# A change to a kernel

A Trainium2 kernel in Tile. Each change is traced through the code before it is run; then its result is given, and at the end why.

## The inputs

From the reference program:

~~~python
D_MODEL = 2048
BATCH = 1
SEQ = 256
DEPTH = 2
CHUNK = 64
Q_BLOCK = 128
D_MIX = D_MODEL
D_POOL = D_MIX // 2
D_DIFF = D_MIX - D_POOL
POOL_WINDOWS = (2, 4, 8, 16)
N_POOL_GROUPS = len(POOL_WINDOWS)
POOL_GROUP_DIM = D_POOL // N_POOL_GROUPS
DIFF_HEADS = 8
DIFF_V_DIM = D_DIFF // DIFF_HEADS
DIFF_QK_DIM = DIFF_V_DIM // 2
D_QK = DIFF_HEADS * 2 * DIFF_QK_DIM
D_IN = 2 * D_POOL + 2 * D_QK + 2 * D_DIFF
ROPE_THETA = 10000.0
EPS = 1e-6
NEG_INF = -1e30
kernel_name = "hybrid_pool_diffattn_sandwich_adaln"
_drawn_inputs = setup_inputs
def setup_inputs(seed: int = 0) -> dict:
    key = jax.random.key(seed)
    ks = jax.random.split(key, 20)
    f32 = jnp.float32
    nrm = lambda k, shape, s: jax.random.normal(k, shape, f32) * s
    x = jax.random.normal(ks[0], (BATCH, SEQ, D_MODEL), f32)
    c = jax.random.normal(ks[1], (BATCH, D_MODEL), f32)
    offset = jax.random.randint(ks[2], (BATCH, 1), 0, 8192, dtype=jnp.int32)
    positions = offset + jnp.arange(SEQ, dtype=jnp.int32)[None, :]
    return {
        "x": x,
        "c": c,
        "positions": positions,
        "w_ada": nrm(ks[3], (DEPTH, D_MODEL, 3 * D_MODEL), 0.1 * D_MODEL ** -0.5),
        "b_ada": nrm(ks[4], (DEPTH, 3 * D_MODEL), 0.01),
        "g_pre": 1.0 + nrm(ks[5], (DEPTH, D_MODEL), 0.02),
        "w_in": nrm(ks[6], (DEPTH, D_MODEL, D_IN), D_MODEL ** -0.5),
        "w_pool": nrm(ks[7], (DEPTH, N_POOL_GROUPS, POOL_GROUP_DIM, POOL_GROUP_DIM), POOL_GROUP_DIM ** -0.5),
        "pool_scale": 1.0 + nrm(ks[8], (DEPTH, D_POOL), 0.02),
        "lambda_q1": nrm(ks[9], (DEPTH, DIFF_QK_DIM), 0.1),
        "lambda_k1": nrm(ks[10], (DEPTH, DIFF_QK_DIM), 0.1),
        "lambda_q2": nrm(ks[11], (DEPTH, DIFF_QK_DIM), 0.1),
        "lambda_k2": nrm(ks[12], (DEPTH, DIFF_QK_DIM), 0.1),
        "subln_g": 1.0 + nrm(ks[13], (DEPTH, DIFF_V_DIM), 0.02),
        "w_out": nrm(ks[14], (DEPTH, D_MIX, D_MODEL), D_MIX ** -0.5),
        "g_post": 1.0 + nrm(ks[15], (DEPTH, D_MODEL), 0.02),
    }
def setup_inputs(seed=0):
    import zlib
    import numpy as np
    out = dict(_drawn_inputs(seed))
    spreads = {}
    factors = {'pool_scale': 3.661, 'lambda_q1': 3.883, 'subln_g': 3.893, 'g_post': 2.684}
    for name, (base, spread) in spreads.items():
        noise = np.random.default_rng([zlib.crc32(name.encode()), seed]).standard_normal(out[name].shape)
        drawn = base * np.exp(spread * noise) if base else spread * noise
        out[name] = __import__('jax').numpy.asarray(drawn.astype(out[name].dtype))
    for name, factor in factors.items():
        out[name] = (out[name] * factor).astype(out[name].dtype)
    return out
~~~

## The kernel

This version passes the check below.

~~~python
import math
from contextlib import ExitStack
import numpy as np
import concourse.bass as bass
import concourse.tile as tile
from concourse import mybir
from concourse._compat import with_exitstack
F32 = mybir.dt.float32
F32R = mybir.dt.float32r
BF16 = mybir.dt.bfloat16
I32 = mybir.dt.int32
AF = mybir.ActivationFunctionType
ALU = mybir.AluOpType
AX = mybir.AxisListType
PSUM = bass.MemoryType.PSUM
DEPTH = 2
S = 256
D = 2048
P = 128
NST = S // P
KT = D // P
NB = 512
H = 8
DQK = 64
HALF = 32
CHUNK = 64
WINDOWS = (2, 4, 8, 16)
EPS = 1e-6
NEG = -1e30
SCALE = 1.0 / math.sqrt(DQK)
LAM_INIT = [0.8 - 0.6 * math.exp(-0.3 * i) for i in range(DEPTH)]
INV_FREQ = (
    1.0, 0.7498942, 0.56234133, 0.4216965, 0.31622776, 0.23713736, 0.17782794, 0.13335215,
    0.1, 0.07498942, 0.056234129, 0.042169649, 0.031622775, 0.023713738, 0.017782794, 0.013335215,
    0.01, 0.0074989423, 0.0056234132, 0.0042169648, 0.0031622779, 0.0023713738, 0.0017782794, 0.0013335215,
    0.001, 0.00074989418, 0.00056234130, 0.00042169649, 0.00031622778, 0.00023713738, 0.00017782794, 0.00013335215,
)
U, GP, Q, K, V, GD = (0, 1), (2, 3), (4, 5), (6, 7), (8, 9), (10, 11)
def _pi_parts():
    hi, lo = 2 * math.pi, 2.4492935982947064e-16
    parts, rem = [], hi
    for _ in range(5):
        q = 2.0 ** (math.floor(math.log2(rem)) - 7)
        p = math.floor(rem / q) * q
        parts.append(p)
        rem -= p
    last = parts[:2] + [(hi - parts[0] - parts[1]) + lo]
    return parts, last
class Unit:
    def __init__(self, w, l, nb, k, first, last, more):
        self.w, self.l, self.nb, self.k = w, l, nb, k
        self.first, self.last, self.more = first, last, more
        self.extras = []
class Kern:
    def __init__(self, ctx, tc, a, out):
        self.tc, self.nc, self.a, self.out = tc, tc.nc, a, out
        pool = lambda name, bufs, **kw: ctx.enter_context(tc.tile_pool(name=name, bufs=bufs, **kw))
        self.cp = pool("cp", 1)
        self.sp = pool("sp", 2)
        self.zp = pool("zp", 12)
        self.hp = pool("hp", 9)
        self.rawp = pool("rawp", 4)
        self.wp = pool("wp", 3)
        self.adap = pool("adap", 3)
        self.tp = pool("tp", 4)
        self.pp = pool("pp", 2)
        self.accp = pool("accp", 4, space=PSUM)
        self.psp = pool("psp", 4, space=PSUM)
        self.dp = pool("dp", 2, space=bass.MemoryType.DRAM)
        self.n = 0
        self.live = 0
    def name(self, s):
        self.n += 1
        return f"{s}{self.n}"
    def t(self, pool, shape, tag, dt=F32, **kw):
        return pool.tile(shape, dt, tag=tag, name=self.name(tag), **kw)
    def ps(self):
        self.live += 1
        return self.t(self.psp, [P, 512], "ps")
    def setup(self):
        nc, a, cp = self.nc, self.a, self.cp
        c_row = [self.t(self.adap, [1, D // 2], "ada") for _ in range(2)]
        for i in range(2):
            nc.sync.dma_start(c_row[i], a["c"][:, i * D // 2 : (i + 1) * D // 2])
        self.pos_i = self.t(cp, [P, NST], "posi", I32)
        nc.sync.dma_start(self.pos_i, a["positions"])
        self.invf = self.t(cp, [P, HALF], "invf")
        nc.sync.dma_start(self.invf, a["invf"])
        self.cols = self.t(cp, [P, DEPTH, 80], "cols")
        nc.sync.dma_start(self.cols, a["cols"])
        self.ident = self.t(cp, [P, P], "ident")
        nc.sync.dma_start(self.ident, a["ident"])
        self.ones = self.t(cp, [1, P], "ones")
        nc.vector.memset(self.ones, 1.0)
        self.halfpi = self.t(cp, [P, 1], "halfpi")
        nc.vector.memset(self.halfpi, math.pi / 2)
        self.ind = self.t(cp, [1, P], "ind", BF16)
        nc.vector.memset(self.ind, 0.0)
        nc.vector.memset(self.ind[:, 0:CHUNK], 1.0)
        self.neg = self.t(cp, [1, CHUNK], "neg", BF16)
        nc.vector.memset(self.neg, NEG)
        self.sqj = self.t(cp, [P, NB], "sqj", BF16)
        self.load_x()
        self.cb = self.t(cp, [P, D], "cb")
        for j in range(4):
            b = self.ps()
            nc.tensor.matmul(b, self.ones, c_row[j // 2][0:1, (j % 2) * 512 : (j % 2 + 1) * 512], start=True, stop=True)
            nc.scalar.copy(self.cb[:, j * 512 : (j + 1) * 512], b)
            if j == 2:
                self.squares(0)
        self.live -= 4
        self.rope_angles()
        self.b1 = self.t(cp, [P, DEPTH, 32], "b1")
        nc.vector.tensor_scalar(self.b1, self.cols[:, :, 16:48], 1.0, None, op0=ALU.add)
        self.mod = [self.t(cp, [P, 2, 48], f"mod{l}") for l in range(DEPTH)]
        self.A = [self.t(cp, [P, KT], f"A{l}") for l in range(DEPTH)]
        self.B = [self.t(cp, [P, KT], f"B{l}") for l in range(DEPTH)]
    def load_x(self):
        self.x = [self.t(self.cp, [P, D], f"x{st}") for st in range(NST)]
        for st in range(NST):
            self.nc.sync.dma_start(self.x[st], self.a["x"][st * P : (st + 1) * P, :])
    def late_setup(self):
        nc, a, cp = self.nc, self.a, self.cp
        self.band = self.t(cp, [P, 4, 272], "band")
        nc.sync.dma_start(self.band, a["band"])
        lam = self.t(self.tp, [P, DEPTH, 4, DQK], "t2")
        nc.sync.dma_start(lam.rearrange("p l v d -> p (l v d)"), a["lam"].partition_broadcast(P))
        for _ in range(self.LAG):
            yield 0
        self.nlam = self.t(cp, [P, DEPTH], "nlam")
        prod = self.t(self.tp, [P, 2 * DEPTH, DQK], "t2")
        for l in range(DEPTH):
            for j in range(2):
                nc.vector.tensor_tensor(prod[:, 2 * l + j, :], lam[:, l, 2 * j, :], lam[:, l, 2 * j + 1, :], op=ALU.mult)
        dots = self.t(self.sp, [P, 2 * DEPTH], "lamdots")
        nc.vector.tensor_reduce(dots, prod, axis=AX.X, op=ALU.add)
        ex = self.t(self.sp, [P, DEPTH, 2], "lamexp")
        nc.scalar.activation(ex.rearrange("p l j -> p (l j)"), dots, AF.Exp)
        for l in range(DEPTH):
            nc.vector.scalar_tensor_tensor(
                self.nlam[:, l : l + 1], ex[:, l, 1:2], LAM_INIT[l], ex[:, l, 0:1], op0=ALU.subtract, op1=ALU.subtract
            )
    def rope_angles(self):
        nc, cp = self.nc, self.cp
        v = nc.vector
        W = NST * HALF
        ft, it = self.t(self.tp, [P, 5, W], "t2"), self.t(self.tp, [P, 2, W], "t2", I32)
        pos = self.t(cp, [P, NST], "posf")
        v.tensor_copy(pos, self.pos_i)
        ang, nf, nh, nl, mag = (ft[:, i, :] for i in range(5))
        ni, hi_i = it[:, 0, :], it[:, 1, :]
        for st in range(NST):
            v.tensor_scalar(ang[:, st * HALF : (st + 1) * HALF], self.invf, pos[:, st : st + 1], None, op0=ALU.mult)
        parts, last = _pi_parts()
        inv = 1.0 / (2 * math.pi)
        sh = 8192.0
        v.tensor_scalar(ni, ang, inv, None, op0=ALU.mult)
        v.tensor_copy(nf, ni)
        v.tensor_scalar(hi_i, nf, 1.0 / sh, None, op0=ALU.mult)
        v.tensor_copy(nh, hi_i)
        v.scalar_tensor_tensor(nl, nh, -sh, nf, op0=ALU.mult, op1=ALU.add)
        terms = [(41000.0 * sh * p, nh, sh * p) for p in parts] + [(sh / 2 * p, nl, p) for p in parts]
        terms.sort(key=lambda z: -z[0])
        for _, n, c in terms:
            v.scalar_tensor_tensor(ang, n, -c, ang, op0=ALU.mult, op1=ALU.add)
        v.tensor_scalar(ni, ang, inv, None, op0=ALU.mult)
        v.tensor_copy(nf, ni)
        for c in last:
            v.scalar_tensor_tensor(ang, nf, -c, ang, op0=ALU.mult, op1=ALU.add)
        v.scalar_tensor_tensor(mag, ang, -1.0, ang, op0=ALU.mult, op1=ALU.max)
        self.mag, self.ang = mag, ang
    def rope_sines(self):
        nc, cp = self.nc, self.cp
        mag, ang = self.mag, self.ang
        self.cos = [self.t(cp, [P, NST, HALF], f"cos{i}") for i in range(2)]
        self.sin = [self.t(cp, [P, NST, 2, HALF], f"sin{i}") for i in range(2)]
        cos, sin = self.cos[1], self.sin[1]
        nc.scalar.activation(cos.rearrange("p s d -> p (s d)"), mag, AF.Sin, bias=self.halfpi, scale=-1.0)
        a3 = ang.rearrange("p (s d) -> p s d", s=NST)
        nc.scalar.activation(sin[:, :, 1, :], a3, AF.Sin)
    def rope_tables(self):
        v, cos, sin = self.nc.vector, self.cos[1], self.sin[1]
        v.tensor_scalar(sin[:, :, 0, :], sin[:, :, 1, :], -1.0, None, op0=ALU.mult)
        v.tensor_scalar(self.cos[0], cos, SCALE, None, op0=ALU.mult)
        v.tensor_scalar(self.sin[0], sin, SCALE, None, op0=ALU.mult)
    def rsqrt(self, ss, n, mul, tag, eng):
        x = self.t(self.sp, [P, n], tag + "x")
        yi = self.t(self.sp, [P, n], tag + "y", I32)
        self.rsqrt_start(x, yi, ss, mul, eng)
        y = yi.bitcast(F32)
        h = self.t(self.sp, [P, n], tag + "h")
        for _ in range(3):
            if eng is self.nc.vector:
                eng.scalar_tensor_tensor(h, y, -0.5, y, op0=ALU.mult, op1=ALU.mult)
                eng.tensor_tensor(h, h, x, op=ALU.mult)
                eng.scalar_tensor_tensor(y, h, 1.5, y, op0=ALU.add, op1=ALU.mult)
            else:
                eng.tensor_tensor(h, y, y, op=ALU.mult)
                eng.tensor_tensor(h, h, x, op=ALU.mult)
                eng.tensor_scalar(h, h, -0.5, 1.5, op0=ALU.mult, op1=ALU.add)
                eng.tensor_tensor(y, y, h, op=ALU.mult)
        return y
    def rsqrt_start(self, x, yi, ss, mul, eng):
        v = self.nc.vector
        eng.tensor_scalar(x, ss, mul, EPS, op0=ALU.mult, op1=ALU.add)
        v.tensor_scalar(yi, x.bitcast(I32), 1, None, op0=ALU.logical_shift_right)
        v.tensor_scalar(yi, yi, -1, 0x5F3759DF, op0=ALU.mult, op1=ALU.add)
    def split(self, src, shape, hi_tag, lo_tag, pool):
        parts = [self.t(pool, shape, tag, F32R) for tag in (hi_tag, lo_tag)]
        self.split_into(*parts, src)
        return parts
    def split_into(self, hi, lo, src):
        self.nc.scalar.copy(hi, src)
        self.nc.vector.tensor_tensor(lo, src, hi.bitcast(F32), op=ALU.subtract)
    def ada_load(self, lead=False):
        if self.to_load:
            l, nt, i = self.to_load.pop(0)
            w = self.t(self.zp, [P, D // 2], "z") if lead else self.t(self.adap, [P, D // 2], "ada")
            self.nc.sync.dma_start(w, self.a["w_ada"][l, nt][:, i * D // 2 : (i + 1) * D // 2])
            self.loaded.append(w)
    def ada(self, l, nt, i, load=True):
        w = self.loaded.pop(0)
        self.nc.vector.scalar_tensor_tensor(
            w, w, 1.0, self.cb[:, i * D // 2 : (i + 1) * D // 2], op0=ALU.mult, op1=ALU.mult,
            accum_out=self.mod[l][:, i, nt : nt + 1],
        )
        if load:
            self.ada_load()
        if i and 16 <= nt < 32:
            self.ab(l, nt - 16)
            self.made[l] = nt - 15
            kp = (nt - 16) // 2
            if nt % 2 and l == self.l and kp not in self.begun:
                self.side.insert(0, self.begin_h(l, kp))
        if i and nt == 47:
            self.side.insert(0, self.gate(l))
    def ab(self, l, kt):
        v = self.nc.vector
        sl, m = slice(kt, kt + 1), self.mod[l]
        sc = slice(16 + kt, 17 + kt)
        v.scalar_tensor_tensor(self.A[l][:, sl], m[:, 0, sc], m[:, 1, sc], self.b1[:, l, sl], op0=ALU.add, op1=ALU.add)
        v.tensor_tensor(self.A[l][:, sl], self.A[l][:, sl], self.cols[:, l, 48 + kt : 49 + kt], op=ALU.mult)
        v.scalar_tensor_tensor(self.B[l][:, sl], m[:, 0, sl], m[:, 1, sl], self.cols[:, l, sl], op0=ALU.add, op1=ALU.add)
    def gate(self, l):
        nc = self.nc
        col = self.t(self.sp, [P, KT], "gcol")
        nc.vector.tensor_tensor(col, self.mod[l][:, 0, 32:48], self.mod[l][:, 1, 32:48], op=ALU.add)
        nc.vector.tensor_tensor(col, col, self.b1[:, l, 16:32], op=ALU.add)
        nc.vector.tensor_tensor(col, col, self.cols[:, l, 64:80], op=ALU.mult)
        yield 1
        b = self.ps()
        nc.tensor.transpose(b[0:KT, 0:P], col, self.ident)
        yield 0
        row = self.t(self.sp, [KT, P], "grow", bufs=1)
        nc.scalar.copy(row, b[0:KT, 0:P])
        self.live -= 1
        far = self.t(self.dp, [1, D], "gate")
        nc.sync.dma_start(far.rearrange("o (k p) -> (o k) p", p=P), row)
        while len(self.cat) < 4 or not self.pooled >= 4:
            yield 0
        self.G = self.t(self.cp, [P, D], "Gw")
        nc.sync.dma_start(self.G, far.partition_broadcast(P))
        self.G_made = True
    def squares(self, st):
        if st == 0:
            self.xss = self.t(self.sp, [P, NST, 4], "xss")
        for j in range(4):
            self.nc.scalar.activation(
                self.sqj, self.x[st][:, j * 512 : (j + 1) * 512], AF.Square, accum_out=self.xss[:, st, j : j + 1]
            )
    def pre_norm(self, eng):
        s1 = self.t(self.sp, [P, NST], "xs1")
        self.nc.vector.tensor_reduce(s1, self.xss, axis=AX.X, op=ALU.add)
        self.xr = self.rsqrt(s1, NST, 1.0 / D, "xr", eng)
        self.begun = set()
    def begin_h(self, l, kp, lead=False):
        self.begun.add(kp)
        return self.make_h(l, kp, lead)
    def make_h(self, l, kp, lead=False):
        nc = self.nc
        eng = nc.vector if lead else nc.gpsimd
        xn = self.t(self.tp, [P, NST, S], "t2")
        for st in range(NST):
            eng.tensor_scalar(xn[:, st, :], self.x[st][:, kp * S : (kp + 1) * S], self.xr[:, st : st + 1], None, op0=ALU.mult)
        yield 1
        b = self.ps()
        for i in range(2):
            for st in range(NST):
                nc.tensor.transpose(b[:, i * S + st * P : i * S + (st + 1) * P], xn[:, st, i * P : (i + 1) * P], self.ident)
        yield 0
        hf = self.t(self.tp, [P, 2, S], "hf", bufs=2)
        parts = [self.t(self.hp, [P, 2, S], tag, F32R) for tag in ("hhi", "hlo")]
        for i in range(2):
            kt = 2 * kp + i
            while kt >= self.made[l]:
                yield 0
            nc.scalar.activation(
                hf[:, i, :], b[:, i * S : (i + 1) * S], AF.Identity,
                bias=self.B[l][:, kt : kt + 1], scale=self.A[l][:, kt : kt + 1],
            )
            if lead:
                self.split_into(*(p[:, i, :] for p in parts), hf[:, i, :])
        self.live -= 1
        if not lead:
            self.split_into(*parts, hf)
        self.h[kp] = parts
    def load(self, u):
        u.raw = self.t(self.rawp, [P, 2, NB], "raw")
        self.nc.sync.dma_start(u.raw, self.a[u.w][u.l, u.nb][:, u.k : u.k + 2, :])
    def mm(self, u, acc, sts=range(NST)):
        nc = self.nc
        hi, lo = u.parts
        kw = {"skip_group_check": True} if u.more else {}
        lh, ll = (self.h if u.w == "w_in" else self.cat)[u.k // 2]
        for i in range(2):
            order = [(st, p) for st in sts for p in ((lh, hi), (lh, lo), (ll, hi))]
            if u is self.units[0]:
                order = [(st, p) for p in ((lh, hi), (ll, hi), (lh, lo)) for st in sts]
            f = u.first and i == 0 and not u.more
            e = u.last and i == 1
            seen = {st: 0 for st in sts}
            for st, (a, b) in order:
                seen[st] += 1
                nc.tensor.matmul(
                    acc[st], a[:, i, st * P : (st + 1) * P], b[:, i, :], start=f and seen[st] == 1, stop=e and seen[st] == 3, **kw
                )
    def accs(self):
        return [self.t(self.accp, [P, NB], "acc") for _ in range(NST)]
    DEEP, RAW, ADA = 2, 4, 3
    BANKS = 4
    TURN = 1
    LATE, LAG = 40, 6
    START = [1, 2]
    RATE = {(0, 0): 0.92, (0, 1): 0.8, (1, 0): 0.8, (1, 1): 1.0}
    ORDER = [Q[0], GD[0], K[0], GD[1], Q[1], GP[0], K[1], GP[1], V[0], U[0], U[1], V[1]]
    def plan(self):
        extras = []
        for l in range(DEPTH):
            for kt in range(KT):
                extras += [(l, nt, i) for nt in (kt, 16 + kt) for i in range(2)]
            extras += [(l, 32 + nt, i) for nt in range(KT) for i in range(2)]
        self.to_load = list(extras)
        units = []
        lead = []
        credit = 0.0
        kp_at = [[None] * 8 for _ in range(DEPTH)]
        def take(to):
            e = extras.pop(0)
            to.append(e)
            if e[2] and 16 <= e[1] < 32 and e[1] % 2:
                kp_at[e[0]][(e[1] - 16) // 2] = len(units) + 3
        while kp_at[0][self.START[0] - 1] is None:
            take(lead)
        for i in range(8):
            if kp_at[0][i]:
                kp_at[0][i] = 0
        for l in range(DEPTH):
            done, ended, visits = [0] * 12, [], []
            if l:
                kp_at[l] = [None if t is None else 0 for t in kp_at[l]]
            while len(ended) < 12:
                for b in range(12):
                    if done[b] == 8:
                        continue
                    av = sum(1 for t in kp_at[l] if t is not None and t <= len(units))
                    if av <= done[b]:
                        while kp_at[l][done[b]] is None:
                            take(units[-1].extras)
                        av = done[b] + 1
                    for kp in range(done[b], av):
                        u = Unit("w_in", l, b, 2 * kp, kp == done[b], kp == av - 1, done[b] > 0)
                        u.end = av == 8
                        units.append(u)
                        credit += self.RATE[l, 0]
                        while credit >= 1 and extras:
                            take(u.extras)
                            credit -= 1
                    done[b] = av
                    if av == 8:
                        ended.append(b)
            block = dict(zip(ended, self.ORDER))
            for u in units:
                if u.w == "w_in" and u.l == l:
                    u.nb = block[u.nb]
            out = [(nb, 0, 4) for nb in range(4)] + [(nb, 4, 8) for nb in (2, 3, 0, 1)]
            for nb, k0, k1 in out:
                if nb == 2 and k0:
                    while extras and extras[0][0] == l:
                        take(units[-2].extras)
                for kp in range(k0, k1):
                    last = kp == k1 - 1 and (k1 == 8 or nb < 2)
                    u = Unit("w_out", l, nb, 2 * kp, kp == 0 or kp == k0 and nb < 2, last, nb < 2 and k0 > 0)
                    u.end = kp == 7
                    units.append(u)
                    credit += self.RATE[l, 1]
                    while credit >= 1 and extras:
                        take(u.extras)
                        credit -= 1
            while l + 1 < DEPTH and kp_at[l + 1][self.START[l + 1] - 1] is None:
                take(units[-9].extras)
        return lead, units
    def run(self):
        lead, self.units = self.plan()
        self.loaded, self.side = [], []
        self.made, self.begun = [0] * DEPTH, set()
        self.l = 0
        self.h, self.cat = {}, {}
        self.at, self.needs, self.pairs, self.turning, self.pools = 0, {}, 0, False, False
        self.setup()
        for i in range(len(lead)):
            if i == len(lead) - 1:
                self.load(self.units[0])
            self.ada_load(True)
        for i in range(1, self.RAW):
            self.load(self.units[i])
            if i <= self.ADA:
                self.ada_load()
        for i, e in enumerate(lead):
            if i == 1:
                self.squares(1)
                self.pre_norm(self.nc.gpsimd)
                self.rope_sines()
            if i == 3:
                for kp in range(self.START[0]):
                    self.side.append(self.begin_h(0, kp, True))
            self.ada(*e, load=False)
            self.advance()
            if i == 4:
                self.rope_tables()
            if i == len(lead) - 2:
                self.nc.scalar.copy(*self.begin_split(0))
        self.end_split(0)
        while self.side:
            self.advance()
        for i in range(1, self.DEEP):
            self.split_unit(i)
        for l in range(DEPTH):
            self.layer(l)
    def split_unit(self, i):
        if i < len(self.units):
            self.nc.scalar.copy(*self.begin_split(i))
            self.end_split(i)
    def begin_split(self, i):
        u = self.units[i]
        u.parts = [self.t(self.wp, [P, 2, NB], tag, F32R) for tag in ("whi", "wlo")]
        return u.parts[0], u.raw
    def end_split(self, i):
        u = self.units[i]
        self.nc.vector.tensor_tensor(u.parts[1], u.raw, u.parts[0].bitcast(F32), op=ALU.subtract)
        if i + self.RAW < len(self.units):
            self.load(self.units[i + self.RAW])
    def advance(self):
        for g in list(self.side):
            if g not in self.needs:
                self.step(g)
            while g in self.needs and self.live + abs(self.needs[g]) <= self.BANKS:
                self.step(g)
                if self.needs.get(g, 0) >= 0:
                    break
    def step(self, g):
        try:
            self.needs[g] = next(g)
        except StopIteration:
            self.needs.pop(g, None)
            self.side.remove(g)
    def drain(self, cond):
        while not cond():
            self.advance()
    def slot(self):
        i = self.at
        u = self.units[i]
        self.split_unit(i + self.DEEP)
        if self.after:
            self.after.pop(0)()
        key = (u.w, u.nb)
        if u.first and key not in self.acc:
            self.preload(i)
        nxt = self.units[i + 1] if i + 1 < len(self.units) else None
        if nxt and u.last and nxt.first and nxt.w == u.w and nxt.l == u.l and nxt.more:
            self.preload(i + 1)
        self.mm(u, self.acc[key])
        self.at += 1
    def beside(self, u):
        self.advance()
        for e in u.extras:
            self.ada(*e)
    def preload(self, i):
        u = self.units[i]
        self.acc[u.w, u.nb] = acc = self.accs()
        if u.more:
            z = self.z if u.w == "w_in" else self.y
            for st in range(NST):
                self.nc.scalar.copy(acc[st], z[u.nb][:, st, :])
    def layer(self, l):
        self.l = l
        if l:
            self.squares(0)
            self.squares(1)
            self.pre_norm(self.nc.vector)
            self.h = {}
            for kp in range(self.made[l] // 2):
                self.side.append(self.begin_h(l, kp, kp < 2))
            self.drain(lambda: 0 in self.h)
        self.load_small(l)
        self.done, self.turned, self.pooled = set(), set(), 0
        self.z, self.y, self.acc, self.after = {}, {}, {}, []
        self.cat = {}
        self.G_made = False
        n = 0
        while self.units[self.at].w == "w_in":
            u = self.units[self.at]
            self.drain(lambda: u.k // 2 in self.h)
            self.slot()
            if u.last:
                self.after.append(lambda u=u: self.end_visit(u))
            self.beside(u)
            n += 1
            if n == self.LATE and l == 0:
                self.side.append(self.late_setup())
            if n == self.LATE + 8:
                self.side.append(self.load_pool_weights(l))
        while self.after:
            self.after.pop(0)()
        self.tail(l)
    def end_visit(self, u):
        nc, nb = self.nc, u.nb
        acc = self.acc.pop(("w_in", nb))
        if u.k // 2 == 0 or nb not in self.z:
            self.z[nb] = self.t(self.zp, [P, NST, NB], "z")
        z = self.z[nb]
        if u.end and nb in Q + K:
            self.rope(nb, acc)
        else:
            for st in range(NST):
                nc.scalar.activation(z[:, st, :], acc[st], AF.Silu if nb in GP + GD and u.end else AF.Copy)
        if u.end:
            self.done.add(nb)
            self.finished(u.l, nb)
    def load_small(self, l):
        nc = self.nc
        self.wps = self.t(self.cp, [P, 8, S], "Gw")
        self.subln = self.t(self.cp, [P, P], "subln")
    def load_pool_weights(self, l):
        nc = self.nc
        nc.sync.dma_start(self.subln, self.a["subln_g"][l : l + 1, :].partition_broadcast(P))
        nc.sync.dma_start(self.wps, self.a["w_pool"][l])
        wp = self.wps.rearrange("p (g c) d -> p g c d", g=4)
        pss = []
        for g in (0, 2):
            pss.append(self.t(self.tp, [P, 2, S], "t2"))
            nc.sync.dma_start(
                pss[-1].rearrange("p g d -> p (g d)"), self.a["pool_scale"][l : l + 1, g * S : (g + 2) * S].partition_broadcast(P)
            )
        for _ in range(self.LAG):
            yield 0
        nc.gpsimd.tensor_scalar(self.subln, self.subln, 1.0 - LAM_INIT[l], None, op0=ALU.mult)
        for g in (0, 2):
            for ct in range(2):
                w = wp[:, g : g + 2, ct, :]
                nc.gpsimd.tensor_tensor(w, w, pss[g // 2], op=ALU.mult)
            yield 0
    def finished(self, l, nb):
        if nb in GD:
            z = self.z[nb]
            for st in range(NST):
                zz = z[:, st, :].rearrange("p (h d) -> p h d", h=4)
                self.nc.gpsimd.tensor_tensor(zz, zz, self.subln.unsqueeze(1).to_broadcast([P, 4, P]), op=ALU.mult)
        for b in range(2):
            if nb in (U[b], GP[b]) and {U[b], GP[b]} <= self.done:
                self.side += [self.pool_group(l, 2 * b), self.pool_group(l, 2 * b + 1)]
            if nb in (Q[b], K[b], V[b], GD[b]) and {Q[b], K[b], V[b], GD[b]} <= self.done:
                self.side += [self.heads(l, 2 * b), self.heads(l, 2 * b + 1)]
    def rope(self, nb, acc):
        nc, v = self.nc, self.nc.vector
        z = self.z[nb]
        self.drain(lambda: not self.turning)
        self.turning = True
        rot = []
        cos, sin = (x[0 if nb in Q else 1] for x in (self.cos, self.sin))
        for st in range(NST):
            zz = acc[st].rearrange("p (g e d) -> p g e d", e=2, d=HALF)
            t1 = self.t(self.tp, [P, 8, 2, HALF], "rt", bufs=3)
            t2 = self.t(self.tp, [P, 8, 2, HALF], "rt", bufs=3)
            cosb = cos[:, st, :].unsqueeze(1).to_broadcast([P, 16, HALF])
            v.tensor_tensor(t1.rearrange("p g e d -> p (g e) d"), zz.rearrange("p g e d -> p (g e) d"), cosb, op=ALU.mult)
            for e in range(2):
                sb = sin[:, st, e, :].unsqueeze(1).to_broadcast([P, 8, HALF])
                v.tensor_tensor(t2[:, :, e, :], zz[:, :, 1 - e, :], sb, op=ALU.mult)
            v.tensor_tensor(t1, t1, t2, op=ALU.add)
            rot.append(t1.rearrange("p g e d -> p (g e d)"))
        def turn():
            for _ in range(self.TURN):
                yield 0
            for st in range(NST):
                yield 1
                b = self.ps()
                for h in range(4):
                    nc.tensor.transpose(b[:, h * P : (h + 1) * P], rot[st][:, h * P : (h + 1) * P], self.ident)
                yield 0
                nc.scalar.copy(z[:, st, :], b)
                self.live -= 1
            self.turning = False
            self.turned.add(nb)
        self.side.insert(0, turn())
    def heads(self, l, hp):
        nc, v, gp = self.nc, self.nc.vector, self.nc.gpsimd
        blk, h0 = hp // 2, 2 * (hp % 2)
        qT, kT, vz, gz = (self.z[i[blk]] for i in (Q, K, V, GD))
        sm = lambda tag, n, dt=F32: self.t(self.sp, [P, n], tag, dt)
        nm, s, rs = sm("nm", 8), sm("s", 8), sm("rs", 8)
        while self.pairs >= 2 or not {Q[blk], K[blk]} <= self.turned:
            yield 0
        self.pairs += 1
        p, bank = [], {}
        for h in range(2):
            yield -2 if h else 2
            c = slice((h0 + h) * P, (h0 + h + 1) * P)
            for m in range(2):
                bank[h, m] = b = self.ps()
                r = slice(m * DQK, (m + 1) * DQK)
                for t, o in ((0, b[:, 0:P]), (1, b[:, P : 3 * P])):
                    nk = (t + 1) * P
                    nc.tensor.matmul(o, qT[r, t, c], kT[r, 0 : t + 1, c], start=True, stop=False)
                    nc.tensor.matmul(o[:, nk - CHUNK : nk], self.ind, self.neg, start=False, stop=True)
            yield 0
            p0 = self.t(self.tp, [P, 2, P], "t1")
            p1 = self.t(self.tp, [P, 2, S], "t2")
            p.append((p0, p1))
            for m in range(2):
                b = bank[h, m]
                parts = ((0, b[:, 0:P]), (1, b[:, P : 3 * P]))
                e = [slice(4 * h + 2 * t + m, 4 * h + 2 * t + m + 1) for t in range(2)]
                for t, o in parts:
                    v.tensor_reduce(nm[:, e[t]], o, axis=AX.X, op=ALU.max, negate=True)
                for t, o in parts:
                    nc.scalar.activation(p[h][t][:, m, :], o, AF.Exp, bias=nm[:, e[t]], accum_out=s[:, e[t]])
                self.live -= 1
        v.reciprocal(rs, s)
        s2 = s.rearrange("p (j m) -> p j m", m=2)
        r2 = rs.rearrange("p (j m) -> p j m", m=2)
        co = sm("co", 4)
        v.scalar_tensor_tensor(co, s2[:, :, 0], self.nlam[:, l : l + 1], r2[:, :, 1], op0=ALU.mult, op1=ALU.mult)
        for h in range(2):
            for t in range(2):
                q = p[h][t]
                a = co[:, 2 * h + t : 2 * h + t + 1]
                v.scalar_tensor_tensor(q[:, 0, :], q[:, 1, :], a, q[:, 0, :], op0=ALU.mult, op1=ALU.add)
        yield 2
        bt = [self.ps() for _ in range(2)]
        for h in range(2):
            for t in range(2):
                for j in range(t + 1):
                    nc.tensor.transpose(bt[h][:, (t + j) * P : (t + j + 1) * P], p[h][t][:, 0, j * P : (j + 1) * P], self.ident)
        self.pairs -= 1
        yield 0
        av = self.ps()
        for h in range(2):
            aT = self.t(self.pp, [P, 3, P], "aT")
            nc.scalar.copy(aT.rearrange("p i q -> p (i q)"), bt[h][:, 0 : 3 * P])
            self.live -= 1
            hs = slice((h0 + h) * P, (h0 + h + 1) * P)
            o = av[:, 2 * h * P : (2 * h + 1) * P]
            nc.tensor.matmul(o, aT[:, 0, :], vz[:, 0, hs], start=True, stop=True)
            o = av[:, (2 * h + 1) * P : (2 * h + 2) * P]
            nc.tensor.matmul(o, aT[:, 1, :], vz[:, 0, hs], start=True, stop=False)
            nc.tensor.matmul(o, aT[:, 2, :], vz[:, 1, hs], start=False, stop=True)
        yield 0
        ss = sm("ass", 4)
        for i in range(4):
            nc.scalar.activation(
                self.sqj[:, i * P : (i + 1) * P], av[:, i * P : (i + 1) * P], AF.Square, scale=rs[:, 2 * i : 2 * i + 1],
                accum_out=ss[:, i : i + 1],
            )
        yf = self.rsqrt(ss, 4, 1.0 / P, "ar", gp)
        f = sm("af", 4)
        gp.tensor_tensor(f, yf, r2[:, :, 0], op=ALU.mult)
        yield 0
        yield 0
        for i in range(4):
            h, t = i // 2, i % 2
            g = gz[:, t, (h0 + h) * P : (h0 + h + 1) * P]
            v.scalar_tensor_tensor(g, av[:, i * P : (i + 1) * P], f[:, i : i + 1], g, op0=ALU.mult, op1=ALU.mult)
        self.live -= 1
        yield from self.make_cat(gz, h0, 4 + hp)
    def make_cat(self, z, c0, kp):
        nc = self.nc
        yield 1
        b = self.ps()
        for i in range(2):
            for st in range(NST):
                nc.tensor.transpose(
                    b[:, i * S + st * P : i * S + (st + 1) * P], z[:, st, (c0 + i) * P : (c0 + i + 1) * P], self.ident
                )
        yield 0
        self.live -= 1
        self.cat[kp] = self.split(b.rearrange("p (i s) -> p i s", i=2), [P, 2, S], "hhi", "hlo", self.hp)
    def pool_group(self, l, g):
        nc = self.nc
        half, gg = g // 2, g % 2
        u, gp = self.z[U[half]], self.z[GP[half]]
        yield 1
        b = self.ps()
        for ct in range(2):
            c = slice((2 * gg + ct) * P, (2 * gg + ct + 1) * P)
            o = b[:, ct * S : (ct + 1) * S]
            bd = self.band[:, g, :]
            nc.tensor.matmul(o[:, P:S], u[:, 1, c], bd[:, P : 2 * P], start=True, stop=False)
            nc.tensor.matmul(o[:, P : P + 16], u[:, 0, c], bd[:, 2 * P : 2 * P + 16], start=False, stop=True)
            nc.tensor.matmul(o[:, 0:P], u[:, 0, c], bd[:, 0:P], start=True, stop=True)
        yield 0
        while self.pools:
            yield 0
        self.pools = True
        pt = self.t(self.tp, [P, 2, S], "hf", bufs=2)
        nc.scalar.copy(pt.rearrange("p c s -> p (c s)"), b)
        self.live -= 1
        yield 1
        m = self.ps()
        for st in range(NST):
            for ct in range(2):
                nc.tensor.matmul(
                    m[:, st * S : (st + 1) * S], pt[:, ct, st * P : (st + 1) * P], self.wps[:, 2 * g + ct, :],
                    start=ct == 0, stop=ct == 1,
                )
        self.pools = False
        self.pooled += 1
        yield 0
        zz = gp[:, :, gg * S : (gg + 1) * S]
        nc.vector.tensor_tensor(zz, m.rearrange("p (t d) -> p t d", t=2), zz, op=ALU.mult)
        self.live -= 1
        yield from self.make_cat(gp, 2 * gg, g)
    def tail(self, l):
        nc, v = self.nc, self.nc.vector
        y = self.y
        yss = self.t(self.sp, [P, NST, 4], "yss")
        def keep(nb):
            acc = self.acc.pop(("w_out", nb))
            y[nb] = self.t(self.zp, [P, NST, NB], "z")
            for st in range(NST):
                nc.scalar.copy(y[nb][:, st, :], acc[st])
        def out(nb):
            acc = self.acc.pop(("w_out", nb))
            y[nb] = self.t(self.zp, [P, NST, NB], "z")
            for st in range(NST):
                nc.scalar.activation(self.sqj[:, 0:NB], acc[st], AF.Square, accum_out=yss[:, st, nb : nb + 1])
                v.tensor_tensor(y[nb][:, st, :], acc[st], self.G[:, nb * NB : (nb + 1) * NB], op=ALU.mult)
        while self.at < len(self.units) and (self.units[self.at].w, self.units[self.at].l) == ("w_out", l):
            u = self.units[self.at]
            self.drain(lambda: u.k // 2 in self.cat)
            if u.end:
                self.drain(lambda: self.G_made)
            self.slot()
            if u.end:
                self.after.append(lambda nb=u.nb: out(nb))
            elif u.last:
                self.after.append(lambda nb=u.nb: keep(nb))
            self.beside(u)
        while self.after:
            self.after.pop(0)()
        s1 = self.t(self.sp, [P, NST], "ys1")
        v.tensor_reduce(s1, yss, axis=AX.X, op=ALU.add)
        r = self.rsqrt(s1, NST, 1.0 / D, "yr", v)
        for st in range(NST):
            for nb in range(4):
                c = slice(nb * NB, (nb + 1) * NB)
                v.scalar_tensor_tensor(self.x[st][:, c], y[nb][:, st, :], r[:, st : st + 1], self.x[st][:, c], op0=ALU.mult, op1=ALU.add)
                if l == DEPTH - 1:
                    nc.sync.dma_start(self.out[st * P : (st + 1) * P, c], self.x[st][:, c])
@with_exitstack
def tile_trunk(ctx: ExitStack, tc: tile.TileContext, a, out):
    ctx.enter_context(tc.manual_schedule())
    Kern(ctx, tc, a, out).run()
def _constants():
    s = np.arange(S)
    band = np.zeros((4, S, S), np.float32)
    for g, w in enumerate(WINDOWS):
        d = s[None, :] - s[:, None]
        cnt = np.minimum(s + 1, w).astype(np.float32)
        band[g] = np.where((d >= 0) & (d < w), np.float32(1) / cnt[None, :], np.float32(0)) - np.eye(S, dtype=np.float32)
    blocks = np.concatenate([band[:, :P, :P], band[:, P:, P:], band[:, :P, P : P + 16]], axis=2)
    return {
        "invf": np.broadcast_to(np.array(INV_FREQ, np.float32), (P, HALF)),
        "ident": np.eye(P, dtype=np.float32),
        "band": blocks.transpose(1, 0, 2),
    }
def kernel(**inputs):
    import concourse.bacc as bacc
    from concourse.bass_utils import run_bass_kernel_spmd
    i = {k: np.asarray(v) for k, v in inputs.items()}
    cols = lambda v: v.reshape(DEPTH, -1, P).transpose(2, 0, 1)
    host = {
        "x": i["x"].reshape(S, D),
        "c": i["c"].reshape(1, D),
        "positions": i["positions"].reshape(NST, P).T,
        "cols": np.concatenate([cols(i["b_ada"]), cols(i["g_pre"]), cols(i["g_post"])], axis=2),
        "lam": np.stack([i[k] for k in ("lambda_q1", "lambda_k1", "lambda_q2", "lambda_k2")], axis=1).reshape(1, -1),
        "subln_g": i["subln_g"],
        "pool_scale": i["pool_scale"],
        "w_ada": i["w_ada"].transpose(0, 2, 1).reshape(DEPTH, 48, P, D),
        "w_in": i["w_in"].reshape(DEPTH, KT, P, 12, NB).transpose(0, 3, 2, 1, 4),
        "w_out": i["w_out"].reshape(DEPTH, KT, P, 4, NB).transpose(0, 3, 2, 1, 4),
        "w_pool": i["w_pool"].reshape(DEPTH, 4, 2, P, S).transpose(0, 3, 1, 2, 4).reshape(DEPTH, P, 8, S),
        **_constants(),
    }
    host = {k: np.ascontiguousarray(v) for k, v in host.items()}
    nc = bacc.Bacc("TRN2", target_bir_lowering=False, num_devices=1)
    arrays, args = {}, {}
    for k, v in host.items():
        arrays[f"in_{k}"] = v
        args[k] = nc.dram_tensor(f"in_{k}", v.shape, mybir.dt.from_np(v.dtype), kind="ExternalInput").ap()
    out = nc.dram_tensor("out_0", (S, D), F32, kind="ExternalOutput").ap()
    with tile.TileContext(nc) as tc:
        tile_trunk(tc, args, out)
    r = run_bass_kernel_spmd(nc, [arrays], core_ids=[0])
    return np.asarray(r.results[0]["out_0"]).reshape(1, S, D)
~~~

## The check

Each version is built for the chip and then run in the instruction-level simulator with its race detector on. The run must end, and the outputs must be finite and agree with the reference within bounds. A version can fail by a data race, a semaphore race, a deadlock, NaN or inf, wrong values, a read of memory that it has not written, or a refusal by the build. The simulator fills memory that was never written with NaN and refuses most reads of bytes that still belong to an earlier tile. Tile gives a tile its slot at its first write; tiles of one tag take their slots in the order in which the code first writes them, while other ready work may be reordered; a deadlock over slots is found when the kernel is built.

## Change 1, to the kernel above

~~~diff
--- before.py
+++ after.py
@@ -299,7 +299,10 @@
                 bias=self.B[l][:, kt : kt + 1], scale=self.A[l][:, kt : kt + 1],
             )
             if lead:
-                self.split_into(*(p[:, i, :] for p in parts), hf[:, i, :])
+                hi, lo = (p[:, i, :] for p in parts)
+                nc.scalar.copy(hi, hf[:, i, :])
+                yield 0
+                nc.vector.tensor_tensor(lo, hf[:, i, :], hi.bitcast(F32), op=ALU.subtract)
         self.live -= 1
         if not lead:
             self.split_into(*parts, hf)
~~~

### Trace

1. Diff, one hunk, in `make_h`, `lead` branch only. The call `split_into(*(p[:, i, :] for p in parts), hf[:, i, :])` becomes `nc.scalar.copy(hi, ...)`, then `yield 0`, then the vector subtract into `lo`. Touched: tag `hf` (`bufs=2`, pool `tp`), tags `hhi`/`hlo` (9 each), the `ps` bank `b` with `self.live`, and the point where `self.h[kp]` is set. Shapes and indices are unchanged.

2. Operands. `hi` and `lo` are `[P, S]` slices of F32R tiles, and `hi.bitcast(F32)` is applied to the same slice that `split_into` received. ScalarE writes `hi` in SBUF and VectorE reads two SBUF tensors starting at partition 0. No operand changes kind or memory, and the values are identical.

3. Layer 0 lead. `START[0]` is 1, and `plan` takes extras until (0,17,1), which makes 8 leads. At i=3 one generator is appended. Trip i=3: `xn`, `yield 1`, transposes, `yield 0`. Trip i=4: hf activation for kt=0, copy to `hi`, new yield. Trip i=5: subtract, then kt=1 against `made[0]`=1, so it yields. Trip i=6: yields again. Trip i=7: (0,17,1) sets `made[0]`=2, then activation, copy, new yield. `while self.side: self.advance()` finishes it and sets `self.h[0]`. Only one `hf` tile is live here, so layer 0 starts properly.

4. Can several `make_h` generators run together in layer 1? `layer(1)` appends one per kp in `range(self.made[l] // 2)`, with `lead` = `kp < 2`. The count of `made[1]` is needed. Layer 0 has 96 extras, 8 of them in the lead, leaving 88. The 96 w_in units at rate 0.92 give credit 88.32, so 88 are taken. The 32 w_out units at 0.8 bring 0.32 + 25.6 = 25.92, so 25 extras of layer 1 are taken. Four extras per kt make kt 0..5 complete, so `made[1]` is 6. Any forced `take` in w_in could only raise this. There are thus at least three generators: g0 (lead), g1 (lead), g2 (not lead).

5. State on entry. `tail(0)` drained on all cats and `G_made`, so the old heads and pool generators have ended and `live` is 0.
 First `advance`: g0 steps to `yield 1`, then live+1=1 fits, so it transposes and yields 0; g1 and g2 do the same. `live`=3, and no `hf` tile has been written yet.

6. Second `advance`, from `drain(lambda: 0 in self.h)`:
 - g0: need 0, 3<=4, step. It first-writes hf A with the i=0 activation, copies `hi`, and stops at the new yield. Because `needs` is 0, the while loop breaks.
 - g1: likewise first-writes hf B and stops at the new yield.
 - g2: kt=4 and 5 are below 6. Its first activation is the first write of hf C, and it runs through to `self.split_into(*parts, hf)` without yielding.
 A still has its i=0 subtract, i=1 activation, copy and subtract unissued, and B has the same. In the earlier form, g0 issued everything on A within one step, and B likewise, so a slot was always releasable before C.

7. Does another slot exist for C? `hf = self.t(self.tp, [P, 2, S], "hf", bufs=2)` gives two, both held by A and B. A's release requires all its accessors. The i=1 activation of A is a ScalarE instruction issued only in the third `advance`, behind C's activation on the same engine. ScalarE's queue is strict FIFO, as the Trainium skill's PSUM page states. So C's activation waits for A's release, while A's remaining activation waits behind C's.

8. Could reordering rescue it? The kernel enters `tc.manual_schedule()`, which by its name keeps the written order; its code is not printed. If other ready work could pass C's write, A's second activation would be ready (`made` and bank `b` available). The kernel itself holds guards against this shape: `while self.pools: yield 0` before `pt` on the same `hf` tag, and `self.drain(lambda: not self.turning)` before the `rt` tiles. They keep tiles held over yields within their slots, which fits a written order that is kept.

9. Remaining places. `hhi`/`hlo` have 9 slots and layer 1 starts with three parts in use beside layer 0's old cats (8). Those cats' last readers are already issued by `mm`, so these slots come free. Banks: `live` is 3 at layer 1's start, and `b` stays counted until after the last activation, so no bank is overcommitted there. `xn` in `t2` was fully read by the transposes.

10. Weighing. The values and operands are sound, and layer 0 completes. The fault is at layer 1's start: three `hf` tiles open over two slots, with ScalarE order closing the cycle. It depends on no timing. The forecast is a slot deadlock found while building.

Verdict before the run: it deadlocks (chance of passing: 10 in 100).

### Result

The version deadlocked.

~~~text
DeadlockException: Deadlock detected!
Tile raw922_4191 (needed by I-4192, InstDMACopy from kernel.py::312) is waiting for a slot of tag 'raw' of pool 'rawp' (bufs=4); all of that tag's slots are held by raw879_3995, raw884_4021, raw888_4045, raw892_4066.
Tile hf915_4170 (needed by I-4173, InstActivation from kernel.py::297) is waiting for a slot of tag 'hf' of pool 'tp' (bufs=2); all of that tag's slots are held by hf909_4160, hf912_4165.
Tile t21161_5333 (needed by I-5334, InstTensorScalarPtr from kernel.py::284) is waiting for a slot of tag 't2' of pool 'tp' (bufs=4); all of that tag's slots are held by t21014_4628, t21063_4863, t21112_5098, t2962_4388.
If the tiles on a line above must be live at the same time, raise bufs= for their tag or give some of them another tag.
  line 815, in kernel: with tile.TileContext(nc) as tc:
~~~

## Trying a fix

Steps 6 and 7 found this: hf909 and hf912 are tiles A and B of the two lead generators, and hf915 at I-4173 is the third generator's C, ahead of A's second activation. The raw and t2 lines follow from that stall. C must wait for an issued release.

~~~diff
--- before.py
+++ after.py
@@ -70,4 +70,5 @@
         self.n = 0
         self.live = 0
+        self.opened = 0
     def name(self, s):
         self.n += 1
@@ -289,4 +290,7 @@
                 nc.tensor.transpose(b[:, i * S + st * P : i * S + (st + 1) * P], xn[:, st, i * P : (i + 1) * P], self.ident)
         yield 0
+        while self.opened >= 2:
+            yield 0
+        self.opened += 1
         hf = self.t(self.tp, [P, 2, S], "hf", bufs=2)
         parts = [self.t(self.hp, [P, 2, S], tag, F32R) for tag in ("hhi", "hlo")]
@@ -307,4 +311,5 @@
         if not lead:
             self.split_into(*parts, hf)
+        self.opened -= 1
         self.h[kp] = parts
     def load(self, u):
~~~

The third generator now holds only its bank until both lead generators have issued their last subtracts, so its hf write follows every access of the tile it replaces. Three banks of four stay counted, and the lead generators need no further bank, so the wait ends. No memory is added and the new yield stays. The remaining risk is a second slot cycle in hhi or hlo, which the recounted order does not show. Chance of passing: 91 in 100.

The patched version passed the check.

The build now orders the whole kernel and the check passes; the patched version was not run on a chip. The patch cures the fault: the yield stays and only the third generator's `hf` work moves later, while its bank stays counted longer. "The raw and t2 lines follow from that stall" is likely, not shown. `pt` in `pool_group` uses the same tag outside `self.opened`; a lead pausing beside it would need it counted.

## Why change 1 failed

A tile takes its slot at its first write, in the order in which the code writes the tiles of one tag, and gives it back after its last access. When every slot is held, the wait for one can end only if at least one holder's remaining accesses can all run without the waiting instruction. Here both holders still had an activation written behind it on ScalarE. The slot rule comes from the check's description; that ScalarE keeps the written order comes from `tc.manual_schedule()`, as step 8 read it.

Before the change, a lead step in layer 1 issued every access to its `hf` tile without a pause, since `made` already covered both of its column tiles. That protected the two slots.

On a chip. The build stops while the instructions are being ordered, so no program exists and nothing reaches a chip.

The trace in hindsight. Steps 5 to 7 hold and decided it.

Recounted: 96 × 0.92 = 88.32 gives 88 extras; 0.32 + 25.6 = 25.92 gives 25, of which 24 complete kt 0 to 5, so three generators. The message names two holders and one waiting tile, as step 6 had them.

Step 8 rested on the name `manual_schedule`, whose code is not printed. The result fits its reading: no reordering freed a slot. The trace did not foresee the `raw` and `t2` lines, which are likely downstream. The patched version passed with `bufs=2` unchanged, and no second fault appeared.

To carry over. When a yield is added between the first write and the last access of a pooled tile, count how many tiles of that tag can be held over pauses at once, including those of other branches, and add the next tile that may be first written meanwhile, even by a generator that does not pause there. Compare the sum with `bufs`: here it was two held tiles and one more, over two slots. Then check whether the holders' remaining instructions are written behind the next first write on the same engine.
